# A change to a kernel

A Trainium2 kernel in Tile. Each change is traced through the code before it is run; then its result is given, and at the end why.

## The inputs

From the reference program:

~~~python
D_MODEL = 1024
BATCH = 1
SEQ = 2048
DEPTH = 1
D_INNER = D_MODEL
HEAD_DIM = 64
N_HEADS = D_INNER // HEAD_DIM
N_MIXERS = 2
GRID_W = 64
NA_ROWS = 8
NA_COLS = 16
NA_QBLOCK = 16
NA_KBLOCK = NA_QBLOCK + NA_COLS
DIL_PAIRS = ((128, 1), (512, 4), (2048, 16))
N_DIL_GROUPS = len(DIL_PAIRS)
RMS_EPS = 1e-6
NEG_INF = -1e30
kernel_name = "hybrid_natten_dilated_encoder"
_drawn_inputs = setup_inputs
def setup_inputs(seed: int = 0) -> dict:
    key = jax.random.key(seed)
    ks = jax.random.split(key, 10)
    f32 = jnp.float32
    n_in_a = 4 * D_INNER
    n_in_b = (3 * N_DIL_GROUPS + 1) * D_INNER
    return {
        "x": jax.random.normal(ks[0], (BATCH, SEQ, D_MODEL), f32),
        "norm_0": 1.0 + 0.02 * jax.random.normal(ks[1], (D_MODEL,), f32),
        "w_in_0": jax.random.normal(ks[2], (D_MODEL, n_in_a), f32) * D_MODEL ** -0.5,
        "rpb_0": 0.02 * jax.random.normal(ks[3], (N_HEADS, 2 * NA_ROWS - 1, 2 * NA_COLS - 1), f32),
        "w_out_0": jax.random.normal(ks[4], (D_INNER, D_MODEL), f32) * D_INNER ** -0.5,
        "norm_1": 1.0 + 0.02 * jax.random.normal(ks[5], (D_MODEL,), f32),
        "w_in_1": jax.random.normal(ks[6], (D_MODEL, n_in_b), f32) * D_MODEL ** -0.5,
        "w_out_1": jax.random.normal(ks[7], (D_INNER, D_MODEL), f32) * D_INNER ** -0.5,
        "norm_f": 1.0 + 0.02 * jax.random.normal(ks[8], (D_MODEL,), f32),
    }
def setup_inputs(seed=0):
    import zlib
    import numpy as np
    out = dict(_drawn_inputs(seed))
    spreads = {}
    factors = {'norm_0': 8.0, 'rpb_0': 24.106, 'norm_f': 8.985}
    for name, (base, spread) in spreads.items():
        noise = np.random.default_rng([zlib.crc32(name.encode()), seed]).standard_normal(out[name].shape)
        drawn = base * np.exp(spread * noise) if base else spread * noise
        out[name] = __import__('jax').numpy.asarray(drawn.astype(out[name].dtype))
    for name, factor in factors.items():
        out[name] = (out[name] * factor).astype(out[name].dtype)
    return out
~~~

## The kernel

This version passes the check below. Parts that the changes do not touch are left out, as marked.

~~~python
from contextlib import ExitStack
import numpy as np
import concourse.bass as bass
import concourse.tile as tile
from concourse import mybir
from concourse._compat import with_exitstack
from concourse.masks import make_identity
F32 = mybir.dt.float32
F32R = mybir.dt.float32r
BF16 = mybir.dt.bfloat16
I32 = mybir.dt.int32
AF = mybir.ActivationFunctionType
OP = mybir.AluOpType
PSUM = bass.MemoryType.PSUM
DRAM = bass.MemoryType.DRAM
S, D, H, HD = 2048, 1024, 16, 64
ROWS, GW, KH, KW = 32, 64, 8, 16
NK = D // 128
# ... lines 19 to 32 left out
TYPE_ROWS = [(0, 11), (-4, 11), (-4, 8)]
TYPE_COLS = [(0, 24), (-8, 24), (-8, 16)]
MASK_N = [[(u1 - u0) * (v1 - v0) for v0, v1 in TYPE_COLS] for u0, u1 in TYPE_ROWS]
MASK_ALL = sum(sum(n) for n in MASK_N[:2])
LAST_ALL = sum(MASK_N[2])
KINDS = {"q": 0, "k": 4, "v": 8, "g": 12}
def mask_table():
    out = []
    for t, (u0, u1) in enumerate(TYPE_ROWS):
        T = (0, 1, 3)[t]
        for c, (v0, v1) in enumerate(TYPE_COLS):
            C = (0, 1, 3)[c]
            half, qr, col, strip, kr, kc = np.ogrid[:2, T * 8:T * 8 + 8, :8, :(v1 - v0) // 8, T * 8 + u0:T * 8 + u1, :8]
            qc = C * 16 + half * 8 + col
            kc = C * 16 + v0 + strip * 8 + kc
            rs = np.clip(qr - KH // 2, 0, ROWS - KH)
            cs = np.clip(qc - KW // 2, 0, GW - KW)
            ok = (kr >= rs) & (kr < rs + KH) & (kc >= cs) & (kc < cs + KW)
            out.append(np.where(ok, 0.0, NEG).astype(np.float32).reshape(128, -1))
    return np.concatenate(out, axis=1)
def strips(C):
    out = []
    for s in range(KEY_COLS[C][0] // 8, KEY_COLS[C][1] // 8):
        halves = [h for h in range(2) if abs(2 * C + h - s) <= 1]
        out.append((s, s - KEY_COLS[C][0] // 8, halves[0] * 64, len(halves) * 64))
    return out
@with_exitstack
def build(ctx, tc, x, xr, xt, wg, rpb, last, w_out, n0, nf, masks, out):
    nc = tc.nc
    ctx.enter_context(tc.manual_schedule())
    dram = ctx.enter_context(tc.tile_pool(name="dram", bufs=1, space=DRAM))
    qd = [dram.tile([128, S], F32, name=f"qd{p}") for p in range(NP)]
    kd = [dram.tile([128, S], F32, name=f"kd{p}") for p in range(NP)]
# ... lines 66 to 71 stand in the diff
        return lambda shape, dt, nm: p.tile(shape, dt, name=nm, tag=name)
    one = ctx.enter_context(tc.tile_pool(name="one", bufs=1))
    xs = pool("xs", 32)
    wp = pool("wp", 8)
    raw = pool("raw", 6)
    kp = pool("kp", 2)
    qp = pool("qp", 2)
    vp = pool("vp", 2)
    vhalf = []
    def vh(shape, dt, nm):
        if not vhalf:
            t = vp([128, 1024], dt, nm)
            vhalf.extend((t[:, :512], t[:, 512:]))
        return vhalf.pop(0)
    sp = pool("sp", 2)
    xp = pool("xp", 8)
    mkp = pool("mkp", 1)
    pt = pool("pt", 1)
    mp = pool("mp", 10)
    ep = pool("ep", 2)
    def sixths():
        t = pt([128, 3072], F32R, "sixths")
        return [t[:, i * 512:i * 512 + 512] for i in range(6)]
    lp = pool("lp", 1)
    ev = pool("ev", 8)
# ... lines 97 to 99 left out
    def bank(n, name):
        return banks.tile([128, n], F32, name=name, tag="bank")
    z = ev([128, 512], BF16, "z")
    nc.vector.memset(z, 0.0)
    zp = bank(512, "zp")
    for _ in range(8):
# ... lines 106 to 116 left out
    def rsqrt(y, m, n):
# ... lines 118 to 120 left out
        nc.vector.tensor_scalar(y.bitcast(I32), h, -1, 0x5F3759DF, op0=OP.mult, op1=OP.add)
        for _ in range(3):
            nc.vector.tensor_tensor(a, y, y, OP.mult)
            nc.vector.scalar_tensor_tensor(a, a, -0.5, m, op0=OP.mult, op1=OP.mult)
            nc.vector.scalar_tensor_tensor(y, a, 1.5, y, op0=OP.add, op1=OP.mult)
    MK = []
    def load_masks():
        MK.append(mkp([128, MASK_ALL], BF16, "mk"))
# ... lines 129 to 131 left out
    raws, wh, wl, asked_at = {}, {}, {}, {}
    woh, wol = {}, {}
    quarters = {"B11": (0, 0), "B12": (0, 1), "B21": (1, 0), "B22": (1, 1)}
    def load_item(it):
        kind, a, b = it
        t = raws[it] = raw([128, 512], F32, "raw")
# ... lines 138 to 140 left out
        elif kind == "w":
            nc.sync.dma_start(t, wg[a[0], :, 512 * b:512 * b + 512])
        else:
            nc.sync.dma_start(t, w_out[a * 128:(a + 1) * 128, b * 512:(b + 1) * 512])
    def use_item(it):
        kind, a, b = it
        state["event"] = clock[0]
        t = raws.pop(it)
        if kind == "x":
            normed("x%d1" % (a // 4 + 1), b, a % 4, t)
            split_to(hh[a, b], hl[a, b], t, None)
        elif kind == "w":
            u, ph = a
            if KINDS["v"] <= u < KINDS["g"]:
                t = t.rearrange("p (k c) -> p k c", c=256)
                a = u // 2 * 2, ph
                if u % 2 == 0:
                    wh[a, b] = wp([128, 2, 512], F32R, "wh")
                    wl[a, b] = wp([128, 2, 512], F32R, "wl")
                s = slice(u % 2 * 256, u % 2 * 256 + 256)
                h, l = wh[a, b][:, :, s], wl[a, b][:, :, s]
            else:
                w = wp([128, 2, 512], F32R, "w")
                wh[a, b], wl[a, b] = h, l = w[:, 0], w[:, 1]
            nc.scalar.activation(h, t, AF.Copy)
            nc.vector.tensor_tensor(l, t, h.bitcast(F32), OP.subtract)
        else:
            h, l = xs([128, 512], F32R, "woh"), xs([128, 512], F32R, "wol")
# ... lines 169 to 195 left out
    def spread_rstd(c):
        p = bank(512, "prb")
        h, l = dgs.pop(c)
        nc.tensor.matmul(p, onesr, h, start=True, stop=False)
        nc.tensor.matmul(p, onesr, l, start=False, stop=True)
        rb[c] = rbp([128, 512], F32, "rb")
        if c < 2:
            nc.scalar.activation(lay("k", rb[c]), of("k", p), AF.Copy)
        else:
            nc.scalar.activation(rb[c], p, AF.Copy)
# ... lines 206 to 255 left out
        for _ in range(n):
# ... lines 257 to 276 left out
    def store(key, lag, f):
        n = len(later)
        while n and later[n - 1][0] > clock[0] + lag:
            n -= 1
        later.insert(n, (clock[0] + lag, key, f))
    def due(n):
        clock[0] += n
        while later and later[0][0] <= clock[0]:
            later.pop(0)[2]()
    written = set()
    def must(*keys):
        assert all(k in written for k in keys), keys
# ... lines 289 to 297 left out
    def give(kind, hp, c, t, bank_=False):
# ... lines 299 to 302 left out
        to, at = (lambda o: lay(kind, o), of(kind, t)) if bank_ else (lambda o: o, t)
# ... lines 304 to 333 left out
    def evac_v(u, t, p):
        v = ev([128, 512], F32, "v")
        nc.scalar.activation(v, p, AF.Copy, scale=rth[:, t:t + 1] if t < 8 else 0.5)
        dst = vd[u].rearrange("h n d -> n h d")[t * 128:t * 128 + 128]
        written.add(("v", u, t))
        store(("v", u, t), 8, lambda: nc.sync.dma_start(dst, v.rearrange("p (h d) -> p h d", h=4)))
    order7 = (1, 6, 2, 7, 5, 4, 3)
    uses = {1: ("A11", "B11"), 2: ("A12", "B21"), 3: ("S4", "B22"), 4: ("A22", "T4"),
            5: ("S1", "T1"), 6: ("S2", "T2"), 7: ("S3", "T3")}
    quarter = {"A11": 0, "A12": 1, "A21": 2, "A22": 3}
    def seven_products(us, c0, X1, also):
        seq = [(n, P) for n in range(len(us)) for P in order7]
        last = len(us) - 1
        A, F, B, U = {}, {}, {}, {}
# ... lines 348 to 353 left out
        def form(n, P):
            src = A[n, uses[P][0]]
            F[n, P] = t = wp([128, 2, 512], F32R, "f")
            nc.scalar.activation(t[:, 0], src, AF.Copy)
            nc.vector.tensor_tensor(t[:, 1], src, t[:, 0].bitcast(F32), OP.subtract)
# ... lines 359 to 363 left out
        def product(n, P):
# ... lines 365 to 369 left out
            for k in range(4):
                c = slice(k * 128, k * 128 + 128)
                for m in range(3):
                    nc.tensor.matmul(B[n, P], t[:, int(m == 2), c], x[k][int(m == 1)],
                                     start=P in (1, 6, 5) and k == 0 and m == 0, stop=k == 3 and m == 2,
                                     skip_group_check=True)
# ... lines 376 to 380 left out
        def add(n, i, P):
            kind = us[n][0]
            U[n, i] = xp([128, 512], F32, "u")
            nc.vector.tensor_tensor(lay(kind, U[n, i]), of(kind, B[n, P]), lay(kind, U[n, 1]), OP.add)
# ... lines 385 to 391 left out
        def ahead(i, lead=6):
            n, j = divmod(i, 7)
            if j == 5 and n + 2 <= last:
                for f in ("A21", "A22", "A11"):
                    load_w(n + 2, f)
            if j == 0 and n + 1 <= last:
                load_w(n + 1, "A12")
            while made[0] < len(seq) and made[0] <= i + lead:
                form(*seq[made[0]])
                made[0] += 1
            f = {0: "S1", 1: "S2", 2: "S3", 4: "S4"}.get(j)
            if f and n + 1 <= last:
                sum_(n + 1, f)
        def run():
            then = []
            for i, (n, P) in enumerate(seq):
# ... lines 408 to 414 left out
                elif P == 2:
                    if c0 == 0:
                        evac(kind, 2 * j, c0, B[n, 2], then)
                    else:
                        then.append(lambda kind=kind, j=j, p=B[n, 2]: give(kind, 2 * j, c0, p, True))
                elif P == 7:
                    add(n, "3", 7)
                elif P == 5:
                    out_(n, 1, c0 + 1, 5, U[n, "3"], then)
                elif P == 4:
                    out_(n, 1, c0, 4, U[n, 1], then)
                elif P == 3:
# ... lines 427 to 429 left out
                ahead(i)
# ... lines 431 to 433 left out
        return ahead, run
# ... lines 435 to 437 left out
    def load_x(c0, f, k, to, cols=slice(0, 512)):
        r, c = int(f[1]) - 1, int(f[2]) - 1 + c0
        nc.sync.dma_start(to[:, cols], xt[(4 * r + k) * 128:(4 * r + k + 1) * 128, c * 512 + cols.start:c * 512 + cols.stop])
    def normed(f, c, k, t):
        nc.vector.scalar_tensor_tensor(t, t, gain(f, k), rb[c], op0=OP.mult, op1=OP.mult)
    def split_to(h, l, t, scale):
        if scale is None:
            nc.scalar.activation(h, t, AF.Copy)
            nc.vector.tensor_tensor(l, t, h.bitcast(F32), OP.subtract)
        else:
            nc.scalar.activation(h, t, AF.Copy, scale=scale)
            nc.vector.scalar_tensor_tensor(l, t, scale, h.bitcast(F32), op0=OP.mult, op1=OP.subtract)
    VR, W = {}, {}
    def load_v0(u, a, b, t=None, cols=slice(0, 512), by=nc.sync):
        key = u, a, b
        if key not in VR:
            VR[key] = t or raw([128, 512], F32, "raw")
        o = 512 * b
        by.dma_start(VR[key][:, cols], wg[KINDS["v"] + 2 * u + a, :, o + cols.start:o + cols.stop])
    def split_v(u, a, b, ks=(0, 1), by=None, fresh=True):
        t = VR[u, a, b].rearrange("p (k c) -> p k c", c=256)
        if ks[0] == 0 and (a == 0 if by is None else a == 1) and fresh:
            W[u, b] = wp([128, 2, 512], F32R, "wh"), wp([128, 2, 512], F32R, "wl")
        s, k = slice(a * 256, a * 256 + 256), slice(ks[0], ks[-1] + 1)
        h, l = W[u, b][0][:, k, s], W[u, b][1][:, k, s]
        if by is None:
            nc.scalar.activation(h, t[:, k], AF.Copy)
        else:
            by.tensor_copy(h, t[:, k])
        nc.vector.tensor_tensor(l, t[:, k], h.bitcast(F32), OP.subtract)
        if (a, ks[-1]) == (1, 1):
            for a in range(2):
                del VR[u, a, b]
    ps = {}
    def values_of(X1, u, ts, ks):
        for t in ts:
            if ks[0] == 0:
                ps[t] = bank(512, "pv")
        for k in ks:
            x = X1["B%d%d" % (k // 4 + 1, ts[0] // 4 % 2 + 1)][k % 4]
            h, l = W[u, k // 2][0][:, k % 2], W[u, k // 2][1][:, k % 2]
            for m, (a, b) in enumerate(((x[0], h), (x[0], l), (x[1], h))):
                for t in ts:
                    o = slice(t % 4 * 128, t % 4 * 128 + 128)
                    nc.tensor.matmul(ps[t], a[:, o], b, start=k == 0 and m == 0, stop=k == NK - 1 and m == 2)
                    due(1)
    def place_of(slot_):
        return slot_[0]([128, slot_[1]], F32R, "t")[:, :512] if isinstance(slot_, tuple) else slot_
    X2 = {}
    L2 = {}
    more_rows = {}
    def stage_one():
        us = [("k", j) for j in range(4)] + [(k, j) for j in range(4) for k in "qg"]
        X1 = {f: [(xs([128, 512], F32R, "h"), xs([128, 512], F32R, "l")) for _ in range(4)]
              for f in ("B12", "B11", "B21", "B22")}
        spot = mkp([128, 3, 512], F32, "spot")
        land = {f: [p([128, n], F32, "land")[:, :512] for _ in range(4)]
                for f, p, n in (("x22", xp, 512), ("x11", vh, 512))}
        land["x12"] = [kp([128, 960], F32, "land")[:, :512] for _ in range(2)] + [xp([128, 512], F32, "land") for _ in range(2)]
        sixth = sixths()
        land["x21"] = [spot[:, k] for k in range(3)] + [lp([128, 512], F32, "land")]
        slots = [(mp, 512)] * 8 + [(sp, 512)] * 2 + sixth[:2] + [(vh, 512)] * 4
        slots += sixth[2:] + [(mp, 512)] * 2 + [(qp, 512)] * 2
        def load(f, k):
            load_x(0, f, k, land[f][k])
        def split(f, t, k, scale=None):
            if f == "T1":
                X1.setdefault(f, []).append((xs([128, 512], F32R, "h"), xs([128, 512], F32R, "l")))
            elif f[0] == "T":
                X1.setdefault(f, []).append((place_of(slots.pop(0)), place_of(slots.pop(0))))
            split_to(*X1[f][k], t, scale and gain(scale, k))
        rows_in = {}
        def load_rows(*hs):
            for t, j in hs:
                rows_in[t, j] = mp([128, 512], F32, "row")
                nc.sync.dma_start(rows_in[t, j], xr[t * 128:t * 128 + 128, 512 * j:512 * j + 512])
# ... lines 514 to 521 stand in the diff
            if m < 8 and i == 2:
                more_rows[m] = xp([128, 512], F32, "row"), xp([128, 512], F32, "row")
                for j in range(2):
                    nc.sync.dma_start(more_rows[m][j], xr[(8 + m) * 128:(9 + m) * 128, 512 * j:512 * j + 512])
            if m < 8 and i == 6:
                for j, t in enumerate(more_rows.pop(m)):
                    square(8 + m, j, t)
                if m in (3, 7):
                    stats(2 + m // 4)
            if (n, i) == (-3, 1):
                diagonal(2)
            if (n, i) == (-3, 3):
                spread_rstd(2)
            if (n, i) == (-3, 5):
                spot2 = mkp([128, 3, 512], F32, "spot")
                L2["x11"] = [spot2[:, k] for k in range(3)] + [lp([128, 512], F32, "land")]
                for k in range(4):
                    load_x(2, "x11", k, L2["x11"][k])
            if (n, i) == (-2, 2):
                L2["x21"] = [xp([128, 512], F32, "land") for _ in range(4)]
                for k in range(4):
                    load_x(2, "x21", k, L2["x21"][k])
            if (n, i) in norms:
                f, k = norms[n, i]
                normed(f, 2, k, L2[f][k])
            if (n, i) == (-3, 4):
                diagonal(3)
            if n == 0:
                if i == 0:
                    for a, b in ((0, 0), (1, 0), (0, 1)):
                        load_v0(0, a, b)
                    X2["B11"] = [(xs([128, 512], F32R, "h"), xs([128, 512], F32R, "l")) for _ in range(4)]
                    for k in (0, 1):
                        split_to(*X2["B11"][k], L2["x11"][k], None)
                elif i == 1:
                    for a, b in ((1, 1), (0, 2), (1, 2)):
                        load_v0(0, a, b)
                    for k in (2, 3):
                        split_to(*X2["B11"][k], L2["x11"][k], None)
                    split_v(0, 0, 0)
                    split_v(0, 1, 0)
                elif i == 2:
                    X2["B21"] = [(xs([128, 512], F32R, "h"), xs([128, 512], F32R, "l")) for _ in range(4)]
                    split_v(0, 0, 1)
                elif i == 3:
                    split_v(0, 1, 1)
                    L2["x12"] = [vh([128, 512], F32, "land") for _ in range(4)]
                    for k in range(4):
                        load_x(2, "x12", k, L2["x12"][k])
                    for a in range(2):
                        load_v0(0, a, 3)
                elif i in (4, 5):
                    for k in (0, 1) if i == 4 else (2, 3):
                        split_to(*X2["B21"][k], L2["x21"][k], None)
                    if i == 5:
                        split_v(0, 0, 2)
                        split_v(0, 1, 2)
        norms = {(-2, 3): ("x11", 0), (-2, 5): ("x11", 1), (-1, 0): ("x11", 2), (-1, 1): ("x11", 3),
                 (-1, 3): ("x21", 0), (-1, 4): ("x21", 1), (-1, 5): ("x21", 2), (-1, 6): ("x21", 3)}
        ahead, run = seven_products(us, 0, X1, also)
        parts_ = slice(0, 256), slice(256, 512)
        load_v0(0, 0, 0, cols=parts_[0], by=nc.scalar)
        load_x(0, "x11", 0, land["x11"][0], parts_[0])
        nc.scalar.activation(onesr, ones, AF.Copy)
        load_v0(0, 1, 0, cols=parts_[0])
        load_x(0, "x11", 0, land["x11"][0], parts_[1])
        load_v0(0, 0, 0, cols=parts_[1])
        load_v0(0, 1, 0, cols=parts_[1])
        load("x11", 1)
        for b in (1, 2, 3):
            for j in range(2):
                for a in range(2):
                    if b == 1:
                        load_v0(0, a, b, cols=parts_[j])
                    elif j == 0:
                        load_v0(0, a, b, ev([128, 512], F32, "raw") if b == 3 else None)
                load("x%d1" % (b // 2 + 1), (2 * b + j) % 4)
        for k in range(4):
            load("x12", k)
        halves_of = lambda c: [(4 * c + t, j) for t in range(4) for j in range(2)]
        load_rows(*halves_of(0)[:6])
        for k in range(4):
            load("x22", k)
        for k in range(NK):
            if k == 0:
                for h in range(2):
                    if h == 0:
                        split_v(0, 1, 0, (0,), nc.vector)
                    split_to(*(t[:, parts_[h]] for t in X1["B11"][0]), land["x11"][0][:, parts_[h]], gain("x11", 0))
                    if h == 0:
                        split_v(0, 0, 0, (0,), fresh=False)
                    values_of(X1, 0, (2 * h, 2 * h + 1), (0,))
                continue
            elif k == 1:
                split_v(0, 0, 0, (1,))
                split_v(0, 1, 0, (1,))
            elif k in (2, 3):
                split_v(0, 0, 1, (k - 2,))
                split_v(0, 1, 1, (k - 2,))
            elif k % 2 == 0:
                split_v(0, 0, k // 2)
                split_v(0, 1, k // 2)
            f = "x%d1" % (k // 4 + 1)
            split("B" + f[1:], land[f][k % 4], k % 4, f)
            values_of(X1, 0, (0, 1, 2, 3), (k,))
        for k in range(4):
            split("B12", land["x12"][k], k, "x12")
        square_rows(*halves_of(0)[:6])
        load_rows(*halves_of(0)[6:])
        for a, b in ((0, 0), (1, 0), (0, 1), (1, 1)):
            load_v0(1, a, b)
        values_of(X1, 0, (4, 5), range(4))
        for k in range(4):
            split("B22", land["x22"][k], k, "x22")
        square_rows(*halves_of(0)[6:])
        load_rows(*halves_of(1)[:4])
        values_of(X1, 0, (4, 5), range(4, 8))
        stats(0)
        for t in range(4):
            evac_v(0, t, ps[t])
        square_rows(*halves_of(1)[:4])
        load_rows(*halves_of(1)[4:])
        for a, b in ((0, 2), (1, 2), (0, 3), (1, 3)):
            load_v0(1, a, b, ev([128, 512], F32, "raw") if b == 3 else None)
        for b in range(4):
            values_of(X1, 0, (6, 7), (2 * b, 2 * b + 1))
            if b == 0:
                split_v(1, 0, 0)
                split_v(1, 1, 0)
                square_rows(*halves_of(1)[4:])
                stats(1)
                for t in (4, 5):
                    evac_v(0, t, ps[t])
            else:
                split_v(1, 0, b)
                split_v(1, 1, b)
        for k in range(4):
            y = ev([128, 512], F32, "y")
            a, b, c = land["x11"][k], land["x12"][k], land["x22"][k]
            nc.scalar.activation(y, b, AF.Copy, scale=gain("x12", k))
            nc.vector.tensor_tensor(b, b, a, OP.subtract)
            nc.vector.scalar_tensor_tensor(c, c, gain("x22", k), y, op0=OP.mult, op1=OP.subtract)
            nc.vector.scalar_tensor_tensor(a, a, gain("x11", k), c, op0=OP.mult, op1=OP.add)
        for t in (6, 7):
            evac_v(0, t, ps[t])
        def tile_v(t, *do):
            values_of(X1, 1, (t,), range(NK))
            for f in do:
                f()
        def t4():
            for k in range(4):
                d = land["x21"][k]
                nc.vector.scalar_tensor_tensor(d, d, gain("x21", k), land["x11"][k], op0=OP.mult, op1=OP.subtract)
        def some(f, x, *ks):
            return lambda: [split(f, land[x][k], k) for k in ks]
        def slot(*is_):
            return lambda: [ahead(i, -1) for i in is_]
        def t1(*ks):
            return lambda: [split("T1", land["x12"][k], k, "x11") for k in ks]
        v = lambda t: lambda: evac_v(1, t, ps[t])
        tile_v(4, some("T2", "x11", 0, 1, 2, 3))
        tile_v(5, v(4), t4, slot(-9), some("T3", "x22", 0, 1))
        tile_v(6, v(5), some("T3", "x22", 2, 3), slot(-8, -7))
        tile_v(7, v(6), lambda: diagonal(0), some("T4", "x21", 0), slot(-6))
        tile_v(0, v(7), lambda: spread_rstd(0), some("T4", "x21", 1), lambda: diagonal(1))
        tile_v(1, v(0), lambda: spread_rstd(1), t1(0, 1, 2))
        tile_v(2, v(1), t1(3), some("T4", "x21", 2, 3))
        values_of(X1, 1, (3,), (0, 1))
        v(2)()
        ahead(-5)
        values_of(X1, 1, (3,), (2, 3))
        ahead(-4)
        ahead(-3)
        values_of(X1, 1, (3,), (4, 5))
        ahead(-2)
        values_of(X1, 1, (3,), (6, 7))
        ahead(-1)
        v(3)()
        run()
    def stage_two():
        x12, x11, x21 = L2["x12"], L2["x11"], L2["x21"]
        x22 = [xp([128, 512], F32, "land") for _ in range(4)]
        sixth = sixths()
        for k in range(4):
            load_x(2, "x22", k, x22[k])
        slots = {"T2": [(mp, 512)] * 8,
                 "T3": [(sp, 512)] * 2 + sixth[:5] + [(lp, 512)],
                 "T4": [(vh, 512)] * 4 + [(mp, 512)] * 2 + [sixth[5], (qp, 512)]}
        OW = {}
        def out_rows(k):
            def g():
                if k % 2:
                    spot = mkp([128, 3, 512], F32, "ow")
                    homes = [spot[:, i] for i in range(3)]
                else:
                    homes = [rbp([128, 512], F32, "ow") for _ in range(2)]
                homes += [kp([128, 960], F32, "ow")[:, :512] for _ in range(4 - len(homes))]
                for q, (r_, c_) in quarters.items():
                    OW[q] = homes.pop()
                    nc.sync.dma_start(OW[q], w_out[(4 * r_ + k) * 128:(4 * r_ + k + 1) * 128, c_ * 512:c_ * 512 + 512])
            return g
        def out_sum(k, f):
            def g():
                a, b = {"T1": ("B12", "B11"), "T3": ("B22", "B12"), "T2": ("B22", "B11"), "T4": ("B21", "B22")}[f]
                o = OW[{"T1": "B11", "T3": "B12", "T2": "B22", "T4": "B21"}[f]]
                nc.vector.tensor_tensor(o, OW[a], OW[b], OP.subtract)
            return g
        def out_split(k, f):
            def g():
                o = OW[{"T1": "B11", "T3": "B12", "T2": "B22", "T4": "B21"}[f]]
                h, l = ev([128, 512], F32R, "oh"), ev([128, 512], F32R, "ol")
                split_to(h, l, o, None)
                for i, s in enumerate((h, l)):
                    store(("ow", f, k, i), 5, lambda i=i, s=s: nc.sync.dma_start(wod[f][:, k, i], s.bitcast(F32)))
            return g
        def o(k, *fs):
            return [(out_sum if f[0] == "+" else out_split)(k, "T" + f[-1]) for f in fs]
        sums_at = {}
        for k in range(4):
            n = 2 * k - 8
            for i, f in enumerate([out_rows(k), None, *o(k, "+1", "=1", "+3", "=3", "+2", "=2", "+4", "=4")]):
                if f:
                    sums_at[n + i // 7, i % 7] = f
        def also(n, i):
            if (n, i) in sums_at:
                sums_at[n, i]()
            if n == 0:
                if i == 0:
                    load_ahead()
                    load_e(0, 0, xp)[0]()
                elif i == 1:
                    load_e(0, 0, xp)[1]()
                    load_masks()
                elif i == 2:
                    for f in load_e(order[1][0], 0, homes=accs):
                        f()
                if i in (1, 2, 3, 4):
                    consume(1)
                if i == 5:
                    consume(2)
                if i in (4, 5):
                    bias(0, 0, i - 4)
                if i == 3:
# ... lines 765 to 831 stand in the diff
            hh[4 + k, 2], hl[4 + k, 2] = X2["B21"][k]
            hh[4 + k, 3], hl[4 + k, 3] = X2["B22"][k]
        run()
    def projections():
        for n, (kind, j, ph, c) in enumerate(halves):
            state["half"] = n
            w = (KINDS[kind] + j, ph)
            for a in range(2):
                if n == len(halves) - 5 and a == 0:
                    for k in range(RES_EARLY):
                        load_res(*turns_[k])
                if n == len(halves) - 1:
                    if a == 0:
                        load_og(0)
                        load_og(1)
                    else:
                        store(("og0",), 9, lambda: split_og(0))
                consume(1)
                p = yield from group(w, a, c, n)
                state["event"] = clock[0]
                give(kind, 2 * j + a, c, p, True)
            state["done_halves"] = n + 1
    KT, VT, QT, EM, SG, E = {}, {}, {}, {}, {}, {}
# ... lines 855 to 863 left out
    def load_k(p, T):
# ... lines 865 to 867 left out
        def keys():
            t = kp([128, 960], F32, "kt")
# ... lines 870 to 872 left out
    def load_q(p, T):
        must(("q", p, T))
        def queries():
            QT[p, T] = qp([128, 512], F32, "q")
            nc.sync.dma_start(QT[p, T], qd[p][:, T * 512:T * 512 + 512])
        return queries
    def load_v(p, T):
        r0, r1 = KEY_ROWS[T]
        must(*[("v", p // 4, t) for t in range(r0 // 2, (r1 + 1) // 2)])
        rows = vd[p // 4][p % 4].rearrange("(k s) d -> k s d", s=8)[8 * r0:8 * r1]
        VT[p, T] = t = vp([128, 1024], F32, "vt").rearrange("p (s d) -> p s d", s=8)
        nc.sync.dma_start(t[:8 * (r1 - r0)], rows)
    def load_sg(p, T):
        must(("g", p, T))
        SG[p, T] = sp([128, 512], F32, "sgt")
        nc.sync.dma_start(SG[p, T], sgd[p][:, T * 512:T * 512 + 512])
    def load_e(p, ty, pool_=None, homes=None):
        r0, r1 = (4, 15) if ty == 0 else (0, 15)
        def rows(s):
            t = (homes[s] if homes else (pool_ or ep)([128, 512], F32, "e"))[:, :480]
# ... lines 893 to 895 left out
    def bias(p, ty, cty):
        m0 = sum(sum(n) for n in MASK_N[:ty]) + sum(MASK_N[ty][:cty])
        (u0, u1), (v0, v1) = TYPE_ROWS[ty], TYPE_COLS[cty]
        n = MASK_N[ty][cty]
        sh = lambda a: a.rearrange("p (s u v) -> p s u v", u=u1 - u0, v=8)
        for s in range(2):
            t = mp([128, 512], F32, "em")[:, :n]
            EM[p, ty, cty, s] = t
            (nc.gpsimd if attending[0] or not s else nc.vector).tensor_tensor(
                sh(t), E[p, s][:, u0 + 4:u1 + 4, v0 + 8:v1 + 8].rearrange("p u (s v) -> p s u v", v=8), sh(MK[0][:, m0:m0 + n]), OP.add)
    def load_last(p):
        if p % 2:
            ts = [mp([128, 512], F32, "em") for _ in range(6)]
        else:
            m = mkp([128, 1536], F32, "em")
            e = [ep([128, 512], F32, "em") for _ in range(2)]
            ts = [m[:, :288], m[:, 288:576], m[:, 576:960], m[:, 960:1344], e[0], e[1]]
        fs = []
        at = 0
        for cty, n in enumerate(MASK_N[2]):
            for s in range(2):
                EM[p, 2, cty, s] = t = ts.pop(0)[:, :n]
                fs.append(lambda t=t, a=at, n=n, s=s: nc.sync.dma_start(t, last[2 * p + s, :, a:a + n]))
            at += n
        return fs
# ... lines 921 to 948 left out
    def normalise(i, both=False, between=None):
# ... lines 950 to 964 left out
        put, at = {}, [1024, 1024]
# ... lines 966 to 1013 left out
    def values(i):
# ... lines 1015 to 1022 left out
        for C in cs:
            X.pop((i, C))
            full, part = split(C)
            for b, (strip, _, q0, nq) in enumerate(full + part):
                for s in range(2):
                    h = slice(q0 // 64, (q0 + nq) // 64)
                    at = put[C, strip, s, h.start]
                    to = o[s * 64:s * 64 + 64, C * 128 + q0:C * 128 + q0 + nq]
# ... lines 1031 to 1050 left out
    tiles = S // 128
    def og_ready(n):
        T = n // 4
# ... lines 1054 to 1072 left out
    def add_rows(n, j, ps):
# ... lines 1074 to 1079 left out
        if n == tiles - 1:
# ... lines 1081 to 1083 left out
            for k, s in enumerate(cut):
                to = st[:, (j if k == 0 else 5):(j if k == 0 else 5) + 1]
# ... lines 1086 to 1104 left out
    def finish(n):
# ... lines 1106 to 1127 left out
        def scale():
# ... lines 1129 to 1146 left out
    def run_roots(most=99):
        while roots and most and (roots[0][0] <= clock[0] or ended[0]):
            most -= 1
            _, n, root, scale, send = roots.pop(0)
# ... lines 1151 to 1168 left out
    def outputs():
# ... lines 1170 to 1173 left out
        def ahead(k, i=0):
            n = ready["loaded"]
            if n < PLAIN and place[n] <= k + 4 and og_ready(n):
                load_og(n)
                loaded_at[n] = now()
                ready["loaded"] += 1
            if ready["res"] < min(squared[0] + RES_BUFS, k + 3, len(turns_)):
                more_rows()
            n = ready["split"]
            ready["turn"] = k
            if ended[0] and n < ready["loaded"] and place[n] <= k + 2 and now() - loaded_at[n] >= 28:
                split_og(n)
                ready["split"] += 1
# ... lines 1187 to 1216 left out
    PAIRS = [(n, n + 1) for n in range(PLAIN, tiles - 2, 2)] + [(tiles - 1, tiles - 2)]
    A, F, B, U, R, T4 = {}, {}, {}, {}, {}, {}
# ... lines 1219 to 1225 left out
    def land_first():
        spot = mkp([128, 3, 512], F32R, "t")
# ... lines 1228 to 1237 left out
    def load_rows_of(m, f, home=None):
        n, half = PAIRS[m][int(f[1]) - 1], int(f[2]) - 1
# ... lines 1240 to 1259 left out
    def rows_product(m, P):
        n0, n1 = PAIRS[m]
        if P in (1, 6, 5):
# ... lines 1263 to 1267 left out
        for k in range(4):
            c = slice(k * 128, k * 128 + 128)
            xh, xl = TF[f][k]
            for i, (a, b) in enumerate(((0, xh), (0, xl), (1, xh))):
                nc.tensor.matmul(B[m, P], t[:, a, c], b, start=P in (1, 6, 5) and k == 0 and i == 0, stop=k == 3 and i == 2,
                                 skip_group_check=True)
# ... lines 1274 to 1279 left out
        elif P in (6, 7):
            U[m, P] = xp([128, 512], F32, "u")
            nc.vector.tensor_tensor(U[m, P], B[m, P], U[m, 1], OP.add)
            to = (n0, 1) if P == 6 else (n1, 1)
# ... lines 1284 to 1339 left out
        for i, (m, P) in enumerate(seq):
# ... lines 1341 to 1483 left out
def kernel(**inputs):
# ... lines 1485 to 1488 left out
    xp = x.reshape(4, 8, 8, 8, D).transpose(0, 2, 1, 3, 4).reshape(S, D)
# ... lines 1490 to 1496 left out
    u0, u1 = TYPE_ROWS[2]
    last, at = [], MASK_ALL
# ... lines 1499 to 1504 left out
    wg = np.array([w[u] if KINDS["v"] <= u < KINDS["g"] else w[u].reshape(128, NK, 2, 128).transpose(0, 2, 1, 3).reshape(128, NK, 256)
# ... lines 1506 to 1519 left out
    args = [nc.dram_tensor(f"in_{n}_dram", a.shape, mybir.dt.from_np(a.dtype), kind="ExternalInput").ap()
            for n, a in arrays.items()]
    args.append(nc.dram_tensor("out_0_dram", (S, D), F32, kind="ExternalOutput").ap())
# ... lines 1523 to 1527 left out
~~~

## The check

Each version is built for the chip and then run in the instruction-level simulator with its race detector on. The run must end, and the outputs must be finite and agree with the reference within bounds. A version can fail by a data race, a semaphore race, a deadlock, NaN or inf, wrong values, a read of memory that it has not written, or a refusal by the build. The simulator fills memory that was never written with NaN and refuses most reads of bytes that still belong to an earlier tile. Tile gives a tile its slot at its first write; tiles of one tag take their slots in the order in which the code first writes them, while other ready work may be reordered; a deadlock over slots is found when the kernel is built. The race detector takes semaphore waits and drains, with what follows from them, as order. Queue order serves between TensorE's matmuls and transposes, except in the row-tile case below; on another engine it does not order a compute instruction's write after an earlier compute instruction's read, whatever the distance. It also counts as data races, when nothing orders them, two engines on one PSUM bank and 32-partition quadrant, reads included; two matmuls from different row tiles of one tiling mode into one bank and quadrant; and two Pool instructions in which different Q7 cores both read or both write the same 16 partitions, the cores being counted from each operand's start partition. A wait on an engine's compute instruction covers its earlier compute instructions. Most reads of SBUF or PSUM bytes last written under another tensor's name are refused, padding included.

## Change 1, to the kernel above

~~~diff
--- before.py
+++ after.py
@@ -66,6 +66,7 @@
     sgd = [dram.tile([128, S], F32, name=f"sgd{p}") for p in range(NP)]
     vd = [dram.tile([4, S, 128], F32, name=f"vd{u}") for u in range(2)]
     ogd = [dram.tile([128, 4, NP, 128], F32, name=f"ogd{T}") for T in range(4)]
+    vsd = {f: dram.tile([4, 128, 512], F32, name=f"vsd{f}") for f in ("S1", "S2", "S3", "S4")}
     wod = {f: dram.tile([128, 4, 2, 512], F32, name=f"wod{f}") for f in ("T1", "T2", "T3", "T4")}
     def pool(name, bufs):
         p = ctx.enter_context(tc.tile_pool(name=name, bufs=bufs))
@@ -514,8 +515,28 @@
         def square_rows(*hs):
             for t, j in hs:
                 square(t, j, rows_in.pop((t, j)))
+        VS = {}
+        def value_rows(j):
+            spot = mkp([128, 3, 512], F32, "vs")
+            homes = [spot[:, k] for k in range(3)] + [kp([128, 960], F32, "vs")[:, :512]]
+            a, b = j % 2, j // 2
+            for f, u, h in (("A21", 1, 0), ("A22", 1, 2), ("A11", 0, 0), ("A12", 0, 2)):
+                VS[f] = homes.pop()
+                o = 512 * (b + h)
+                nc.sync.dma_start(VS[f], wg[KINDS["v"] + 2 * u + a, :, o:o + 512])
+        def value_sum(j, f):
+            a, b, to, o = {"S1": ("A21", "A22", "A22", OP.add), "S3": ("A11", "A21", "A21", OP.subtract),
+                           "S2": ("S1", "A11", "A11", OP.subtract), "S4": ("A12", "S2", "A12", OP.subtract)}[f]
+            nc.vector.tensor_tensor(VS[to], VS[a], VS[b], o)
+            VS[f] = s = VS[to]
+            store(("vs", f, j), 3, lambda: nc.sync.dma_start(vsd[f][j], s))
         def also(n, i):
             m = n + len(us) - 1
+            if m < 8:
+                if m % 2 == 0 and i == 0:
+                    value_rows(m // 2)
+                if m % 2 == 0 and i in (3, 4, 5, 6):
+                    value_sum(m // 2, ("S1", "S3", "S2", "S4")[i - 3])
             if (m, i) == (4, 0):
                 reorder_rstd(0)
                 reorder_rstd(1)
@@ -765,67 +786,123 @@
                     load_k(0, 0)()
                     load_q(0, 0)()
         ahead, run = seven_products(units_two, 2, X2, also)
-        def pair(u, ts, *do):
-            for b in range(4):
-                values_of(X2, u, ts, (2 * b, 2 * b + 1))
-                if b < len(do):
-                    do[b]()
-        def both(*fs):
-            return lambda: [f() for f in fs]
-        def block(f, x, *ks):
-            def g():
-                if f not in X2:
-                    X2[f] = [(xs([128, 512], F32R, "h"), xs([128, 512], F32R, "l")) for _ in range(4)]
-                for k in ks:
-                    normed(f, 3, k, x[k])
-                    split_to(*X2[f][k], x[k], None)
-            return g
-        def w(u, b):
-            return lambda: [split_v(u, a, b) for a in range(2)]
-        def lw(u, *bs):
-            return lambda: [load_v0(u, a, b) for b in bs for a in range(2)]
-        def v(u, *ts):
-            return lambda: [evac_v(u, t, ps[t]) for t in ts]
-        def t123(*ks):
-            def g():
-                for k in ks:
-                    a, b, c = x11[k], x12[k], x22[k]
-                    nc.vector.tensor_tensor(c, c, b, OP.subtract)
-                    nc.vector.tensor_tensor(b, b, a, OP.subtract)
-                    nc.vector.tensor_tensor(a, a, c, OP.add)
-            return g
-        def t4(*ks):
-            def g():
-                for k in ks:
-                    nc.vector.tensor_tensor(x21[k], x21[k], x11[k], OP.subtract)
-            return g
+        U1, U2, U3, B = {}, {}, {}, {}
+        w_of = {1: ((0, 0), (0, 1)), 2: ((0, 2), (0, 3)), 3: (("S4", 0), ("S4", 1)), 4: (("A22", 0), ("A22", 1)),
+                5: (("S1", 0), ("S1", 1)), 6: (("S2", 0), ("S2", 1)), 7: (("S3", 0), ("S3", 1))}
+        def load_s(q, *js):
+            for j in js:
+                VR[q, j] = t = raw([128, 512], F32, "raw")
+                nc.sync.dma_start(t, wg[KINDS["v"] + 2 + j % 2, :, 1024 + 512 * (j // 2):1536 + 512 * (j // 2)] if q == "A22" else vsd[q][j])
+        def split_s(q, *js):
+            for j in js:
+                a, b = j % 2, j // 2
+                if a == 0:
+                    W[q, b] = wp([128, 2, 512], F32R, "wh"), wp([128, 2, 512], F32R, "wl")
+                h, l = (t[:, :, a * 256:a * 256 + 256] for t in W[q, b])
+                split_to(h, l, VR.pop((q, j)).rearrange("p (k c) -> p k c", c=256), None)
+        def half(to, ps, u):
+            nc.vector.scalar_tensor_tensor(to, ps, 0.5, u, op0=OP.mult, op1=OP.add)
+        def give_v(u, t, ps, add):
+            v = ev([128, 512], F32, "v")
+            half(v, ps, add)
+            dst = vd[u].rearrange("h n d -> n h d")[t * 128:t * 128 + 128]
+            written.add(("v", u, t))
+            store(("v", u, t), 8, lambda: nc.sync.dma_start(dst, v.rearrange("p (h d) -> p h d", h=4)))
+        def values_product(P, i):
+            if P in (1, 6, 5):
+                B[P, i] = bank(512, "pv")
+                for Q in {1: (2,), 6: (7, 4), 5: (3,)}[P]:
+                    B[Q, i] = B[P, i]
+            ps = B[P, i]
+            f = uses[P][1]
+            o = slice(i * 128, i * 128 + 128)
+            for k in range(4):
+                x, w = X2[f][k], [a[:, k % 2] for a in W[w_of[P][k // 2]]]
+                for m, (a, b) in enumerate(((x[0], w[0]), (x[0], w[1]), (x[1], w[0]))):
+                    nc.tensor.matmul(ps, a[:, o], b, start=P in (1, 6, 5) and k == 0 and m == 0, stop=k == 3 and m == 2,
+                                     skip_group_check=True)
+                    due(1)
+            if P == 1:
+                U1[i] = ep([128, 512], F32, "u1") if i < 2 else kp([128, 960], F32, "u1")[:, :512]
+                nc.scalar.activation(U1[i], ps, AF.Copy, scale=0.5)
+            elif P == 2:
+                evac_v(0, 8 + i, ps)
+            elif P == 6:
+                U2[i] = ev([128, 512], F32, "u2")
+                half(U2[i], ps, U1[i])
+            elif P == 7:
+                U3[i] = xp([128, 512], F32, "u3")
+                half(U3[i], ps, U1[i])
+            elif P == 5:
+                give_v(1, 12 + i, ps, U3[i])
+            elif P == 4:
+                give_v(1, 8 + i, ps, U1[i])
+            else:
+                give_v(0, 12 + i, ps, U2[i])
+        T3, T2 = {}, {}
+        def norm(f, x, *ks):
+            for k in ks:
+                normed(f, 3, k, x[k])
+        def sum3(*ks):
+            for k in ks:
+                T3[k] = xs([128, 512], F32, "t3")
+                nc.vector.tensor_tensor(T3[k], x22[k], x12[k], OP.subtract)
+        def sum2(*ks):
+            for k in ks:
+                T2[k] = xs([128, 512], F32, "t2")
+                nc.vector.tensor_tensor(T2[k], x11[k], T3[k], OP.add)
+        def sum1(*ks):
+            for k in ks:
+                nc.vector.tensor_tensor(x12[k], x12[k], x11[k], OP.subtract)
+        def sum4(*ks):
+            for k in ks:
+                nc.vector.tensor_tensor(x21[k], x21[k], T2[k], OP.subtract)
         def form(f, x, *ks):
-            def g():
-                for k in ks:
+            for k in ks:
+                if f in slots:
                     h, l = (place_of(a) for a in slots[f][2 * k:2 * k + 2])
-                    X2.setdefault(f, []).append((h, l))
-                    split_to(h, l, x[k], None)
-            return g
-        def t1(*ks):
-            def g():
-                for k in ks:
-                    split_to(*X2["B12"][k], x12[k], None)
-                X2["T1"] = X2["B12"]
-            return g
-        pair(0, (8, 9), both(w(0, 3), lambda: spread_rstd(3)), both(lw(1, 0), block("B12", x12, 0, 1)), block("B12", x12, 2, 3),
-             block("B22", x22, 0, 1))
-        pair(0, (10, 11), both(v(0, 8, 9), block("B22", x22, 2, 3)), t123(0), t123(1), lw(1, 1))
-        pair(0, (12, 13), v(0, 10, 11), t123(2), t123(3), both(t4(0, 1, 2, 3), lw(1, 2)))
-        pair(0, (14, 15), both(v(0, 12, 13), w(1, 0)), both(w(1, 1), lw(1, 3)), w(1, 2), w(1, 3))
-        pair(1, (12,), v(0, 14, 15), form("T2", x11, 0), form("T2", x11, 1))
-        pair(1, (13,), both(v(1, 12), form("T2", x11, 2)), form("T2", x11, 3))
-        pair(1, (14,), both(v(1, 13), form("T3", x22, 0)), form("T3", x22, 1))
-        pair(1, (15,), both(v(1, 14), lambda: ahead(-9, -1)), form("T3", x22, 2), form("T3", x22, 3))
-        pair(1, (8,), both(v(1, 15), lambda: ahead(-8, -1)), t1(0), t1(1), lambda: ahead(-7, -1))
-        pair(1, (9,), both(v(1, 8), t1(2)), t1(3), lambda: ahead(-6, -1), form("T4", x21, 0))
-        pair(1, (10,), both(v(1, 9), form("T4", x21, 1)), form("T4", x21, 2), form("T4", x21, 3))
-        pair(1, (11,), both(v(1, 10), lambda: ahead(-5)), lambda: ahead(-4), both(lambda: ahead(-3), lambda: ahead(-2)),
-             both(lambda: ahead(-1), v(1, 11)))
+                else:
+                    h, l = xs([128, 512], F32R, "h"), xs([128, 512], F32R, "l")
+                X2.setdefault(f, []).append((h, l))
+                split_to(h, l, x[k], None)
+        all4 = (0, 1, 2, 3)
+        plan = {
+            (1, 0): [(split_v, 0, 0, 3), (split_v, 0, 1, 3), (load_s, "S2", *all4)],
+            (1, 1): [(norm, "x12", x12, *all4)],
+            (1, 2): [(norm, "x22", x22, *all4)],
+            (1, 3): [(sum3, *all4)],
+            (2, 0): [(sum2, *all4)],
+            (2, 1): [(form, "T2", T2, 0, 1), (split_s, "S2", 0, 1)],
+            (2, 2): [(form, "T2", T2, 2, 3), (split_s, "S2", 2, 3), (load_s, "S3", *all4)],
+            (2, 3): [(sum1, *all4)],
+            (6, 0): [(form, "T3", T3, 0, 1)],
+            (6, 1): [(form, "T3", T3, 2, 3), (split_s, "S3", 0, 1)],
+            (6, 2): [(split_s, "S3", 2, 3), (form, "B22", x22, 0), (load_s, "S1", *all4)],
+            (6, 3): [(form, "B22", x22, 1, 2, 3)],
+            (7, 0): [(form, "T1", x12, 0, 1)],
+            (7, 1): [(split_s, "S1", 0, 1)],
+            (7, 2): [(split_s, "S1", 2, 3), (form, "T1", x12, 2, 3)],
+            (7, 3): [(sum4, 0, 1), (load_s, "A22", *all4)],
+            (5, 0): [(sum4, 2, 3), (form, "T4", x21, 0)],
+            (5, 1): [(form, "T4", x21, 1), (split_s, "A22", 0, 1)],
+            (5, 2): [(form, "T4", x21, 2), (split_s, "A22", 2, 3), (load_s, "S4", *all4)],
+            (5, 3): [(form, "T4", x21, 3)],
+            (4, 0): [(split_s, "S4", 0, 1)],
+            (4, 1): [(split_s, "S4", 2, 3), (ahead, -9, -1), (ahead, -8, -1)],
+            (4, 2): [(ahead, -7, -1)],
+            (4, 3): [(ahead, -6, -1)],
+            (3, 0): [(ahead, -5)],
+            (3, 1): [(ahead, -4)],
+            (3, 2): [(ahead, -3)],
+            (3, 3): [(ahead, -2), (ahead, -1)],
+        }
+        spread_rstd(3)
+        for P in (1, 2, 6, 7, 5, 4, 3):
+            for i in range(4):
+                values_product(P, i)
+                for f, *a in plan[P, i]:
+                    f(*a)
+        X2["B12"] = X2["T1"]
         for k in range(4):
             hh[k, 2], hl[k, 2] = X2["B11"][k]
             hh[k, 3], hl[k, 3] = X2["B12"][k]
~~~

### Trace

1. Hunks in order.
 - DRAM: new `vsd`, four `[4,128,512]` tiles.
 - `stage_one`: `value_rows` takes `mkp` (1 slot) and one `kp` (2 slots). `value_sum` works in place and stores into `vsd` with lag 3. `also` gains calls at m = 0, 2, 4, 6.
 - `stage_two`: direct value products are replaced by seven products for tokens 8 to 15. New users are: `raw` (`load_s`), `wp` (`split_s`), `ep`/`kp` (U1), `ev` (U2, v), `xp` (U3), `xs` (T3, T2, B22, T1) and PSUM `bank`. A `plan` table places the work, and `X2["B12"]` becomes `X2["T1"]`.

2. Sums in `value_sum`. S1 = A21+A22 goes into A22's tile, S3 = A11-A21 into A21's, S2 = S1-A11 into A11's, and S4 = A12-S2 into A12's. Each overwritten operand has had its last use: A21 is needed by S1 and S3 only, and A11 by S3 and then S2. The dict lookup `VS["S1"]` is the A22 tile, which nothing rewrites before S2. The arithmetic holds.

3. Does a late store collide with the next `vs` tile? The lag is 3 clock ticks after i = 6 of unit m, and the next `value_rows` comes at m+2, a whole unit later. The old `spot` tile (x21) has its last read in `some("T4", "x21", 2, 3)`, ahead of `run()`. `spot2` comes at m = 8, i = 5, after the last `vs` at m = 6. The two early `kp` landings (x12[0], x12[1]) are last read by `t1(0, 1, 2)`. Slots there are free.

4. Algebra in `values_product`. The banks are shared as 1+2, 6+7+4 and 5+3. P2 leaves P1+P2, giving u0 tokens 8..11. U2 = P6/2+U1 and U3 = (P6+P7)/2+U1. P5 gives P5/2+U3 for u1 tokens 12..15. P4 gives (P6+P7+P4)/2+U1 for u1 tokens 8..11. P3 gives (P5+P3)/2+U2 for u0 tokens 12..15. With T1 = B12-B11, T3 = B22-B12, T2 = B11+T3 and T4 = B21-T2 these are the right quarters. Only the first matmul of each bank has `start`, and the mid-group reads occur between matmuls that Tile orders by bank, which the Trainium skill's PSUM page permits when synchronised.

5. PSUM count: four banks for P6 stay through P4, and P5 adds four, so eight. The size of `banks` is in left-out lines, so this is not decided here.

6. `wp`, 8 slots. W[0,0..3] fills 8 after (1,0). S2 at (2,1) needs 2 and W[0,0], W[0,1] ended at (1,3). S3 at (6,1) follows the end of W[0,2], W[0,3]. S1 at (7,1) follows the end of S2 at (6,3). A22 at (5,1) follows S3, and S4 at (4,0) follows S1. `ahead(-5)` first forms F (made 0 and 1) at (3,0), once A22 ended at (4,3). By (3,2) there are four F tiles plus four S4 tiles, which is 8. The last two come after P3 i = 3. It fits.

7. `raw`, 6 slots: each `load_s` of four follows the splits of the previous four, for example S4 at (5,2) after `split_s, "A22", 2, 3`. The first, S2 at (1,0), follows `split_v` of the last two tiles. It fits.

8. `xp`, 8 slots: x21 holds 4 and x22 holds 4. x22 is last read by `(form, "B22", x22, 1, 2, 3)` at (6,3). U3 takes slots from (7,0), so 4+4. `ev`: U2 holds 4, and one or two `v` tiles wait 8 ticks while each product issues 12. Both fit.

9. `xs`, 32 slots, one tag (`tag=name`). B11 and B21 were made in `stage_one` as four pairs each: 16 slots. Both stay live, since `run()` still multiplies by B11 (P1) and B21 (P2), and `hh`/`hl` keep them. `sum3` at (1,3) adds T3: 20. `sum2` at (2,0) adds T2: 24. T2 and T3 as split pairs go to `slots`, not `xs`. T3 has its last read at (6,1): 20. B22 has no entry in `slots`, so (6,2) adds 2 and (6,3) adds 6: 28. `(form, "T1", x12, 0, 1)` at (7,0) adds 4: 32, full.

10. What frees a slot before (7,2)? There `(form, "T1", x12, 2, 3)` wants four more, total 36. B22 is needed by P3, T1 by P5, and B11 and B21 by `run()`. The only tiles that could end are T2[0..3], and their last reader is `sum4`: `x21[k], x21[k], T2[k], OP.subtract`. It stands at (7,3) for k = 0, 1 and at (5,0) for k = 2, 3, both after (7,2).

11. Is this a true cycle? The first write of T1[2]'s h is a ScalarE `activation`, which waits for the release of a T2 tile. The l of the same pair is a VectorE subtract that reads h. `sum4` is on VectorE, written later. The kernel enters `tc.manual_schedule()`, which suggests written order on each engine. VectorE then holds at the subtract until h exists, h waits for a T2 slot, and T2 is released only by `sum4` behind that subtract. That closes the loop.

12. Could reordering rescue it? `sum4` needs only x21 and T2, both ready, so a scheduler free to hoist it would release the slots. That escape is the one doubt. The passing code points the other way: `stage_one` first writes `X2["B21"]` only at i = 4 and 5, after P2 of the last unit, so first writes there are placed in written order against the same 32 slots.

13. Weighing: the arithmetic, the DRAM round trip and the other pools hold. The first fault expected is the 33rd live `xs` tile at (7,2), with its release written later on the engine it blocks. A slot deadlock reported by the build is forecast.

Verdict before the run: it deadlocks (chance of passing: 14 in 100).

### Result

The version deadlocked.

~~~text
DeadlockException: Deadlock detected!
Tile h_3425 (needed by I-3427, InstActivation from kernel.py::446) is waiting for a slot of tag 'xs' of pool 'xs' (bufs=32); all of that tag's slots are held by h_2872, h_2874, h_2876, h_2878, h_2930, h_2932, h_2934, h_2936, h_3324, h_3351, h_3355, h_3359, h_3377, h_3381, l_2873, l_2875, l_2877, l_2879, l_2931, l_2933, l_2935, l_2937, l_3325, l_3352, l_3356, l_3360, l_3378, l_3382, t2_3162, t2_3164, t2_3166, t2_3168.
If the tiles on a line above must be live at the same time, raise bufs= for their tag or give some of them another tag.
  line 1600, in kernel: with tile.TileContext(nc) as tc:
~~~

## Trying a fix

Steps 9 to 11 found this fault. `h_3425` is the `h` of `T1[2]` at `(7, 2)`. The 32 holders are 14 `h`, 14 `l` (`B11`, `B21`, `B22`, `T1[0]`, `T1[1]`) and four `t2`. Their last reader, `sum4`, must be written before `(7, 2)`; its inputs are ready.

~~~diff
--- before.py
+++ after.py
@@ -880,9 +880,9 @@
             (6, 2): [(split_s, "S3", 2, 3), (form, "B22", x22, 0), (load_s, "S1", *all4)],
             (6, 3): [(form, "B22", x22, 1, 2, 3)],
-            (7, 0): [(form, "T1", x12, 0, 1)],
-            (7, 1): [(split_s, "S1", 0, 1)],
+            (7, 0): [(form, "T1", x12, 0, 1), (sum4, 0, 1)],
+            (7, 1): [(split_s, "S1", 0, 1), (sum4, 2, 3)],
             (7, 2): [(split_s, "S1", 2, 3), (form, "T1", x12, 2, 3)],
-            (7, 3): [(sum4, 0, 1), (load_s, "A22", *all4)],
-            (5, 0): [(sum4, 2, 3), (form, "T4", x21, 0)],
+            (7, 3): [(load_s, "A22", *all4)],
+            (5, 0): [(form, "T4", x21, 0)],
             (5, 1): [(form, "T4", x21, 1), (split_s, "A22", 0, 1)],
             (5, 2): [(form, "T4", x21, 2), (split_s, "A22", 2, 3), (load_s, "S4", *all4)],
~~~

By `(7, 2)` all four `T2` tiles have had their last read, so `xs` stands at 28 and the last two `T1` pairs bring it to exactly 32. `x21` was already normalised and split into `B21`, and no one else reads it before `T4` is formed, so the values stay the same. The counts of `wp`, `raw`, `ev` and `xp` do not move. What remains is a fault hidden in left-out lines, such as the PSUM bank count or the sums inside `ahead`. Chance of passing: 82 in 100.

The patched version passed the check.

The run confirms the move of `sum4`: the slot deadlock is gone and the outputs agree, though the patched version was not run on a chip. The patch cures the fault and gives up no part of the change; only `sum4` stands earlier. "must be written before `(7, 2)`" is too strict: all of `sum4` could likely also stand at `(7, 2)` itself, ahead of `(form, "T1", x12, 2, 3)`, or both could stand in that order at `(7, 3)`, before P5.

## Why change 1 failed

The check's text gives the rule that tiles of one tag are first written in the order in which the code writes them. Tile releases a tile only after all its accessors. Before the change no separate T2 or T3 tiles stood in `xs`: `t123` worked in place in `x11`, `x12` and `x22`, and `t1` split into the slots of `X2["B12"]`. That VectorE's written order closes the cycle is likely: the message does not name `sum4`.

On a chip. The build stops while the instructions are being ordered, so no program exists and nothing reaches a chip.

The trace in hindsight. The forecast was right, for the right cause. Steps 9 and 10 decided it, and both hold.

Step 11 took VectorE's written order from `tc.manual_schedule()`, which it said only "suggests", and step 12 backed it by analogy with `stage_one`. The result settles the doubt: `sum4` did not free the slots in time where it stood, and the patched version, which differs only in its place, passes.

Step 5 left the bank count open because the size of `banks` is left out. The message does not bear on it, but the patched version leaves the banks as they were and passes, so eight at once did not break the check.

To carry over. When a change adds tiles to a tag or lengthens their lives, count live tiles at every first write in written order. Where the count exceeds the slots, check that the last readers of the tiles to be replaced do not wait, through data or through their engine's order, on the write that needs the slot. Writing those readers first is the plain way to ensure it.
